# A change to a kernel

A Trainium2 kernel in raw Bass. Each change is traced through the code before it is run; then its result is given, and at the end why.

## The inputs

From the reference program:

~~~python
D_MODEL = 2048
BATCH = 1
SEQ = 256
DEPTH = 1
M_HEADS = 4
M_HEAD_DIM = 256
M_WIDTH = M_HEADS * M_HEAD_DIM
M_CHUNK = 64
M_CONV = 4
A_HEADS = 8
A_HEAD_DIM = 128
A_WIDTH = A_HEADS * A_HEAD_DIM
MOBA_BLOCK = 256
MOBA_TOPK = 3
Q_CHUNK = 16
REL_BUCKETS = 32
REL_MAX_DIST = 128
N_GROUPS = 4
EXP_PER_GROUP = 8
N_EXPERTS = N_GROUPS * EXP_PER_GROUP
TOP_K_IN_GROUP = 2
D_FF_EXPERT = 256
N_BRANCH = 2
RMS_EPS = 1e-6
LN_EPS = 1e-5
IN_COLS = 4 * M_WIDTH + 2 * M_HEADS + 3 * A_WIDTH + N_BRANCH * D_MODEL
kernel_name = 'hybrid_mlstm_moba_hmoe'
_drawn_inputs = setup_inputs
def setup_inputs(seed: int = 0) -> dict:
    key = jax.random.key(seed)
    ks = jax.random.split(key, 20)
    f32 = jnp.float32
    def nrm(k, shape, scale):
        return jax.random.normal(k, shape, f32) * scale
    i_bias = nrm(ks[4], (DEPTH, M_HEADS), 0.1)
    f_bias = jnp.linspace(3.0, 6.0, M_HEADS, dtype=f32)[None, :] + nrm(ks[5], (DEPTH, M_HEADS), 0.1)
    return {
        'x': nrm(ks[0], (BATCH, SEQ, D_MODEL), 1.0),
        'norm1_g': 1.0 + nrm(ks[1], (DEPTH, D_MODEL), 0.02),
        'w_in': nrm(ks[2], (DEPTH, D_MODEL, IN_COLS), D_MODEL ** -0.5),
        'conv_w': nrm(ks[3], (DEPTH, M_CONV, 2 * M_WIDTH), M_CONV ** -0.5),
        'if_bias': jnp.concatenate([i_bias, f_bias], axis=-1),
        'mnorm_g': 1.0 + nrm(ks[6], (DEPTH, M_WIDTH), 0.02),
        'w_branch_m': nrm(ks[7], (DEPTH, M_WIDTH, D_MODEL), M_WIDTH ** -0.5),
        'w_branch_a': nrm(ks[8], (DEPTH, A_WIDTH, D_MODEL), A_WIDTH ** -0.5),
        'w_out': nrm(ks[9], (DEPTH, D_MODEL, D_MODEL), D_MODEL ** -0.5),
        'rel_bias': nrm(ks[10], (REL_BUCKETS, A_HEADS), 0.5),
        'norm2_g': 1.0 + nrm(ks[11], (DEPTH, D_MODEL), 0.02),
        'w_grp': nrm(ks[12], (DEPTH, D_MODEL, N_GROUPS), D_MODEL ** -0.5),
        'b_grp': nrm(ks[13], (DEPTH, N_GROUPS), 0.01),
        'w_exp': nrm(ks[14], (DEPTH, D_MODEL, N_EXPERTS), D_MODEL ** -0.5),
        'b_exp': nrm(ks[15], (DEPTH, N_EXPERTS), 0.01),
        'w1': nrm(ks[16], (DEPTH, N_EXPERTS, D_MODEL, D_FF_EXPERT), D_MODEL ** -0.5),
        'w3': nrm(ks[17], (DEPTH, N_EXPERTS, D_MODEL, D_FF_EXPERT), D_MODEL ** -0.5),
        'w2': nrm(ks[18], (DEPTH, N_EXPERTS, D_FF_EXPERT, D_MODEL), D_FF_EXPERT ** -0.5),
        'final_g': 1.0 + nrm(ks[19], (D_MODEL,), 0.02),
    }
def setup_inputs(seed=0):
    import zlib
    import numpy as np
    out = dict(_drawn_inputs(seed))
    spreads = {}
    factors = {'mnorm_g': 3.285, 'b_grp': 4.928, 'b_exp': 11.581, 'final_g': 8.509, 'norm2_g': 2.76}
    for name, (base, spread) in spreads.items():
        noise = np.random.default_rng([zlib.crc32(name.encode()), seed]).standard_normal(out[name].shape)
        drawn = base * np.exp(spread * noise) if base else spread * noise
        out[name] = __import__('jax').numpy.asarray(drawn.astype(out[name].dtype))
    for name, factor in factors.items():
        out[name] = (out[name] * factor).astype(out[name].dtype)
    return out
~~~

## The kernel

This version passes the check below. Parts that the changes do not touch are left out, as marked.

~~~python
from contextlib import ExitStack, contextmanager
import numpy as np
import concourse.bass as bass
from concourse import mybir
F32 = mybir.dt.float32
F32R = mybir.dt.float32r
I32 = mybir.dt.int32
ALU = mybir.AluOpType
ACT = mybir.ActivationFunctionType
AX = mybir.AxisListType
ds = bass.ds
P = 128
T = 256
TT = T // P
D = 2048
DC = D // P
M_HEADS, M_DIM = 4, 256
M_WIDTH = M_HEADS * M_DIM
A_HEADS, A_DIM = 8, 128
A_WIDTH = A_HEADS * A_DIM
CONV = 4
BUCKETS, MAX_DIST = 32, 128
GROUPS, PER_GROUP = 4, 8
EXPERTS = GROUPS * PER_GROUP
FF = 256
FC = FF // P
RMS_EPS, LN_EPS = 1e-6, 1e-5
MASKED = -1e30
COL_QK, COL_V, COL_O = 0, 2 * M_WIDTH, 3 * M_WIDTH
COL_IF = 4 * M_WIDTH
COL_QA = COL_IF + 2 * M_HEADS
COL_KA, COL_VA = COL_QA + A_WIDTH, COL_QA + 2 * A_WIDTH
COL_GATES = COL_VA + A_WIDTH
UNIT = 256
HALF_K = DC // 2
RAW = 4
PAIR_HALVES = 4
UNITS_QK = 2 * M_WIDTH // UNIT
UNITS_QKA = 2 * A_WIDTH // UNIT
UNITS_VO = 2 * M_WIDTH // UNIT
UNITS_VA = A_WIDTH // UNIT
UNITS_GATES = 2 * D // UNIT
UNITS_BRANCH = D // UNIT
UNITS_OUT = D // UNIT
UNIT_QKA = UNITS_QK
UNIT_VO = UNIT_QKA + UNITS_QKA
UNIT_VA = UNIT_VO + UNITS_VO
UNIT_GATES = UNIT_VA + UNITS_VA
UNIT_BRANCH = UNIT_GATES + UNITS_GATES
UNIT_OUT = UNIT_BRANCH + UNITS_BRANCH
UNITS = UNIT_OUT + UNITS_OUT
HALVES = 2 * UNITS
SLOTS = 64
PAIRS = 2 * T
CHUNKS = T // SLOTS
GROUPS_OUT = TT * D // 512
REV = 384
G1_ROW, CONV_ROW, MN_ROW = 0, DC, DC + CONV * DC
G2_ROW = MN_ROW + M_WIDTH // P
PARAM_ROWS = G2_ROW + DC
def bucket_onehot():
    n = np.arange(T)
    half = BUCKETS // 2
    large = half + (np.log(np.maximum(n, 1).astype(np.float32) / half)
                    / np.log(MAX_DIST / half) * (BUCKETS - half)).astype(np.int32)
    bucket = np.where(n < half, n, np.minimum(large, BUCKETS - 1))[::-1]
    return (np.arange(BUCKETS)[:, None] == bucket[None, :]).astype(np.float32)
class Steps:
    def __init__(self, eng, sem):
        self.eng, self.sem, self.n, self.loops = eng, sem, 0, []
    def done(self, ins):
        ins.then_inc(self.sem, 1)
        self.n += 1
        value = self.n
        for i, per in self.loops:
            value = i * per + value
        self.eng.wait_ge(self.sem, value)
    @contextmanager
    def loop(self, start, end, per):
        entered = self.n
        with self.eng.Fori(start, end) as i:
            self.n -= start * per
            self.loops.append((i, per))
            yield i
            self.loops.pop()
            assert self.n == entered - start * per + per, (self.n - entered + start * per, per)
        self.n = entered + (end - start) * per
def layer(nc, x, norm1_g, w_in, conv_w, if_bias, mnorm_g, w_branch_m, w_branch_a, w_out, rel_bias,
          norm2_g, w_grp, b_grp, w_exp, b_exp, w1, w3, w2, final_g, onehot, out):
    ctx = ExitStack()
    with ctx:
        place = {"at": 2048, "end": 229 * 1000}
        def sb(name, shape, dt=F32, at=None):
            size = int(np.prod(shape[1:])) * 4
            where = place["at"] if at is None else at
            if at is None:
                place["at"] += (size + 31) // 32 * 32
            assert where + size <= place["end"], (name, where + size)
            return nc.alloc_sbuf_tensor_at(name, shape, dt, offset=where)
        def sem(name):
            return ctx.enter_context(nc.semaphore(name))
        KB = 1024
        AT_TOK = place["at"]
        AT_ACT = AT_TOK + 24 * KB
        AT_WRAW = AT_ACT + 32 * KB
        AT_WSPLIT = AT_WRAW + 32 * KB
        AT_GATES = AT_WSPLIT + 32 * KB
        AT_QK = AT_GATES + 32 * KB
        AT_SMALL = AT_QK + 32 * KB
# ... lines 110 to 128 left out
        ident = sb("ident", [P, P])
# ... lines 130 to 132 left out
        before = sb("before", [P, P])
# ... lines 134 to 139 left out
        AT_PHASE = place["at"]
        pick = sb("pick", [M_HEADS, M_HEADS, P])
# ... lines 142 to 148 left out
        aaT = negMT = sb("row_by_head", [M_HEADS, T])
        negM = sb("negM", [P, TT, M_HEADS])
# ... lines 151 to 154 left out
        AT_CONV = place["at"]
# ... lines 156 to 161 left out
        AT_EARLY = AT_CONV + 20 * KB
# ... lines 163 to 196 left out
        AT_SEL = place["at"]
# ... lines 198 to 206 left out
        ps = ctx.enter_context(nc.psum_tensor("ps", [P, 8, 512], F32))
        rev_dram = nc.dram_tensor("rev_dram", (A_HEADS, REV), F32, kind="Internal").ap()
# ... lines 209 to 211 left out
        rounded, split, used, acc_free = sem("rounded"), sem("split"), sem("used"), sem("acc_free")
# ... lines 213 to 224 left out
        aa_turned, aaT_ready, aa_spread, negM_ready, negM_turned, negMT_ready, mt_ready, expm_ready = (
            sem(n) for n in ("aa_turned", "aaT_ready", "aa_spread", "negM_ready", "negM_turned",
                             "negMT_ready", "mt_ready", "expm_ready"))
# ... lines 228 to 266 left out
        def group_place(g):
            return g % 4 // 2, g // 4 * 2 + g % 2
        def halves_sum(bank):
            return bank.rearrange("p (a n) -> p n a", a=2)
        def by_most(eng, experts):
            eng.wait_ge(tab_ready, 1)
            most = eng.value_load(most_i[0:1, 0:1], min_val=0, max_val=T)
            with eng.If(most < SLOTS + 1):
                experts(1)
            with eng.Else():
                experts(CHUNKS)
            eng.end_ifs()
        @contextmanager
        def passes(eng, chunks, steps=None, per=0):
            if chunks == 1:
                yield 0
            elif steps is None:
                with eng.Fori(0, chunks) as c:
                    yield c
            else:
                with steps.loop(0, chunks, per) as c:
                    yield c
# ... lines 289 to 294 left out
            def load(slot, src, half):
                if half is not None:
                    sp.wait_ge(split, half + (1 - RAW))
                sp.dma_start(wraw[:, slot], src).then_inc(raw_loaded[slot], 16)
            def pair(col, half):
                for q in range(PAIR_HALVES):
                    load(q, win_v[:, q % 2, :, ds(col + (q // 2) * UNIT, UNIT)],
                         None if half is None else half + q)
            def pairs(start, units, col, unit):
                with sp.Fori(start, units // 2) as i:
                    pair(i * (2 * UNIT) + col, i * PAIR_HALVES + 2 * unit)
# ... lines 306 to 323 left out
            def load_hidden(b, e):
                sp.dma_start(w13[b][:, 0], w1_v[:, e]).then_inc(w13_loaded[b], 16)
                sp.dma_start(w13[b][:, 1], w3_v[:, e]).then_inc(w13_loaded[b], 16)
            def load_rows(slot, e_of):
                for h in range(2):
                    cols = slice(h * (D // 2), (h + 1) * (D // 2))
                    for b in range(2):
                        sp.dma_start(w2s[b][:, slot, :, cols],
                                     w2_v[:, e_of(b), :, cols]).then_inc(w2_loaded[slot][h], 16)
# ... lines 333 to 340 left out
                def next_hidden(i):
                    for b in range(2):
                        sp.wait_ge(h_summed, i * (2 * chunks) + (2 * chunks + b))
                        load_hidden(b, ds(i * 2 + (b + 2), 1))
# ... lines 345 to 361 left out
        def _(pool):
            steps = Steps(pool, pool_s)
            for primed in (silu_done, hm_turned, ha_summed, br_lo, y_sum, y_ready, x2_ready, h_summed, mix_turned, hid_turned,
                           hid_ready, hidT_ready, mixT_ready, y_summed, ys_ready, scattered, added):
                pool.sem_inc(primed, 1)
            for m in (ident, flip, before, mask_ts, mask_st, pick):
                last = pool.memset(m[:], 0.0)
            pool.memset(upto[:], 1.0)
            pool.memset(power[:], -0.5)
            steps.done(pool.memset(ones[:], 1.0))
            def choose(m, keep, fill, base, pattern, mult):
                return pool.affine_select(out=m[:], in_=m[:], compare_op=keep, fill=fill, base=base,
                                          pattern=pattern, channel_multiplier=mult)
            choose(ident, ALU.not_equal, 1.0, 0, [[-1, P]], 1)
            choose(flip, ALU.not_equal, 1.0, -(P - 1), [[1, P]], 1)
            choose(upto, ALU.is_ge, 0.0, 0, [[1, P]], -1)
            choose(before, ALU.is_ge, 1.0, 0, [[-1, P]], 1)
            choose(mask_ts, ALU.is_ge, MASKED, 0, [[-1, P]], 1)
            choose(mask_st, ALU.is_ge, MASKED, 0, [[1, P]], -1)
            choose(pick, ALU.not_equal, 1.0, 0, [[-1, M_HEADS], [0, P]], 1).then_inc(consts, 1)
            def root(col, n, turn):
                pool.wait_ge(root_go, turn)
                pool.tensor_tensor(stat[:, col:col + n], stat[:, col:col + n], power[:, 0:n], ALU.pow).then_inc(root_done, 1)
            root(2, TT, 1)
            pool.wait_ge(acc_free, UNIT_GATES)
            with steps.loop(0, M_HEADS, 1) as i:
                pool.wait_ge(hm_turned, i + 1)
                pool.wait_ge(ha_summed, i * 2 + 1)
                pool.tensor_copy(pick_now[:], pick[:, ds(i, 1)])
                pool.tensor_copy(qk_now[:, 0:4], qk[:, ds(i * 4, 4)])
                steps.done(pool.tensor_copy(qk_now[:, 4:8], qk[:, ds(i * 4 + 16, 4)]))
                q_now = qk_now[:, 4:8].rearrange("p (a k) t -> p a k t", k=2)[:, :, 0]
                pool.tensor_copy(v_now[:, 0], tok[:, 0, :, ds(i * M_DIM, M_DIM)])
                pool.tensor_scalar(q_now, q_now, float(A_DIM) ** -0.5, None, ALU.mult)
                pool.tensor_copy(v_now[:, 1], tok[:, 2, :, ds(i * M_DIM, M_DIM)]).then_inc(staged, 1)
                root(36, 2, i + 2)
            pool.wait_ge(x2_ready, UNITS_OUT + 1)
            pool.iota(iota_e[:], pattern=[[1, EXPERTS]], base=-SLOTS, channel_multiplier=0,
                      allow_small_or_imprecise_dtypes=True)
            pool.iota(iota_s[:], pattern=[[1, PAIRS]], base=0, channel_multiplier=0,
                      allow_small_or_imprecise_dtypes=True)
            pool.iota(iota_c[:], pattern=[[SLOTS, CHUNKS], [1, SLOTS]], base=0,
                      channel_multiplier=0, allow_small_or_imprecise_dtypes=True).then_inc(iotas, 1)
            root(22, TT, M_HEADS + 2)
            for t in range(TT):
                pool.wait_ge(h2hi_ready, t + 1)
                pool.tensor_tensor(h2lo[:, t], h2n[:, t], h2hi[:, t].bitcast(F32), ALU.subtract).then_inc(h2lo_ready, 1)
            root(42, TT, M_HEADS + 3)
        @block.scalar
        def _(act):
            steps = Steps(act, act_s)
            act.dma_start(param_rows[G1_ROW:CONV_ROW], norm1_g.rearrange("(r c) -> r c", c=P)).then_inc(par_loaded, 16)
# ... lines 414 to 426 left out
            def round_half(q, turn, half):
                act.wait_ge(raw_loaded[q % RAW], turn)
                if half is not None:
                    act.wait_ge(used, half - 1)
                act.activation(wsplit[:, q % 2, :, 0], wraw[:, q % RAW], ACT.Copy).then_inc(rounded, 1)
            def round_ahead(u, unit, i, last=False):
                for q in (2 * u + 2, 2 * u + 3):
                    round_half(q, i * 16 + (16 * (unit // 2 + q // RAW) + 16),
                               i * PAIR_HALVES + (2 * unit + q))
# ... lines 436 to 448 left out
            def round_one(unit, q, i):
                round_half(q, i * 16 + (16 * (unit // 2 + q // RAW) + 16), i * PAIR_HALVES + (2 * unit + q))
            def conv_sigmoid(u, n):
                act.wait_ge(conv_ready, n + 1)
                act.wait_ge(silu_done, n + 1)
                act.activation(csig[:], conv[:, u], ACT.Sigmoid).then_inc(conv_sig, 1)
            def conv_pair(i):
                for u in range(2):
# ... lines 457 to 460 left out
                    if not (isinstance(i, int) and i > 0 and u == 1):
                        round_one(0, 2 * u + 4, i)
                    act.wait_ge(acc_free, n + 1)
                    for b in range(2):
                        last = act.activation(conv[:, u, b], pre[:, b, 0:T], ACT.Copy,
# ... lines 466 to 477 left out
            for unit, units in ((UNIT_QKA, UNITS_QKA), (UNIT_VO, UNITS_VO)):
                with act.Fori(0, units // 2) as i:
                    for u in range(2):
                        round_ahead(u, unit, i)
            act.wait_ge(acc_free, UNIT_VA)
            act.activation(tok[:, 1], tok[:, 1], ACT.Sigmoid).then_inc(o_ready, 1)
            with act.Fori(0, UNITS_VA // 2) as i:
# ... lines 485 to 488 left out
            with act.Fori(0, M_HEADS) as i:
                def ahead(q):
                    round_half(q, i * 32 + (16 * (UNIT_GATES // 2 + q // RAW) + 16),
                               i * 8 + (2 * UNIT_GATES + q))
# ... lines 493 to 512 left out
                ahead(9)
                act.wait_ge(acc_free, i * 4 + (UNIT_GATES + 4))
                act.activation(gates[:, ds(i * 8, 8)], gates[:, ds(i * 8, 8)], ACT.Sigmoid).then_inc(gate_sig, 1)
            round_one(UNIT_BRANCH, 2, 0)
            def y_round(n):
                act.wait_ge(y_sum, n + 2)
                act.activation(act_split[:, ds(n * 2, 2), 0], bsum[:, 0], ACT.Copy).then_inc(y_hi, 1)
            def branch_pair(i):
                for u in range(2):
                    round_one(UNIT_BRANCH, 2 * u + 3, i)
                    if u == 1 or not isinstance(i, int):
                        y_round(i * 2 + (u - 1))
                    round_one(UNIT_BRANCH, 2 * u + 4, i)
# ... lines 526 to 533 left out
            def x2T_copy(u, n):
                act.wait_ge(x2_turned, n + 1)
                act.activation(x2T[:, u], ps[:, u], ACT.Copy).then_inc(x2T_ready, 1)
# ... lines 537 to 609 left out
        def _(pe):
            pe.wait_ge(consts, 1)
            pe.wait_ge(par_loaded, 16 * 9)
            pe.transpose(ps[:, 7, 0:PARAM_ROWS], param_rows[:], ident[0:PARAM_ROWS, 0:PARAM_ROWS]).then_inc(param_turned, 1)
            pe.matmul(ps[0:A_HEADS, 6, 0:T], relb[:], onehot_s[:], start=True, stop=True).then_inc(rev_summed, 1)
            pe.wait_ge(param_ready, 1)
            pe.wait_ge(rev_ready, 1)
# ... lines 617 to 624 left out
            def channel_half(banks, q, first, last_half):
                w = wsplit[:, q % 2]
                for b in range(2):
                    for k in range(HALF_K):
                        a = act_of(q, k)
                        pe.matmul(banks[b], w[:, k, 0, b * P:(b + 1) * P], a, start=first and k == 0,
                                  stop=False)
                        last = pe.matmul(banks[b][:, 0:T], w[:, k, 1, b * P:(b + 1) * P], a[:, 0],
                                         start=False, stop=last_half and k == HALF_K - 1)
                last.then_inc(used, 1)
            def act_of(q, k):
                return act_split[:, (q % 2) * HALF_K + k]
            def token_half(banks, q, first, last_half, rows_half=None):
                rows_half = q % 2 if rows_half is None else rows_half
                w = wsplit[:, q % 2]
                for t in range(TT):
                    for k in range(HALF_K):
                        a = act_of(rows_half, k)
                        pe.matmul(banks[t], a[:, 0, t * P:(t + 1) * P], w[:, k], start=first and k == 0,
                                  stop=False)
                        last = pe.matmul(banks[t][:, 0:UNIT], a[:, 1, t * P:(t + 1) * P], w[:, k, 0],
                                         start=False, stop=last_half and k == HALF_K - 1)
                last.then_inc(used, 1)
            def half(kind, q, half_no, unit_no, bank=0):
                pe.wait_ge(split, half_no + 1)
                if q % 2 == 0 and unit_no is not None:
                    pe.wait_ge(acc_free, unit_no - 1)
                u = (q // 2) % 2
                kind([ps[:, bank + 2 * u], ps[:, bank + 2 * u + 1]], q, q % 2 == 0, q % 2 == 1)
            def stage_pair(kind, unit, i):
                for q in range(PAIR_HALVES):
                    half(kind, q, i * PAIR_HALVES + (2 * unit + q), i * 2 + (unit + q // 2))
            def stage(kind, unit, start, units):
                with pe.Fori(start, units // 2) as i:
                    stage_pair(kind, unit, i)
            for q in range(PAIR_HALVES):
                pe.wait_ge(bank_free, min(DC, (q + 1) * HALF_K))
                half(channel_half, q, q, None)
            stage(channel_half, 0, 1, UNITS_QK)
            pe.wait_ge(wif_ready, 1)
            for t in range(TT):
                out_if = ps[:, 4, t * 16:(t + 1) * 16]
                for k in range(DC):
                    pe.matmul(out_if, act_split[:, k, 0, t * P:(t + 1) * P], wif[:, k], start=k == 0, stop=False)
                    last = pe.matmul(out_if[:, 0:8], act_split[:, k, 1, t * P:(t + 1) * P], wif[:, k, 0],
                                     start=False, stop=k == DC - 1)
            last.then_inc(if_summed, 1)
            stage(channel_half, UNIT_QKA, 0, UNITS_QKA)
            pe.wait_ge(ls_ready, 1)
            pe.matmul(ps[:, 5, 0:4], upto[:], lst[:, 0], start=True, stop=True)
            pe.matmul(ps[:, 5, 4:8], ones[:], lst[:, 0], start=True, stop=False)
            pe.matmul(ps[:, 5, 4:8], upto[:], lst[:, 1], start=False, stop=True).then_inc(cum_summed, 1)
            stage(token_half, UNIT_VO, 0, UNITS_VO)
            pe.wait_ge(aa_ready, 1)
            for t in range(TT):
                last = pe.transpose(ps[0:M_HEADS, 6, t * P:(t + 1) * P], aa[:, t], ident[:])
            last.then_inc(aa_turned, 1)
            for i in range(UNITS_VA // 2):
                if i == 1:
                    pe.wait_ge(aaT_ready, 1)
                    for h in range(M_HEADS):
                        last = pe.matmul(ps[:, 4 + h // 2, (h % 2) * T:(h % 2 + 1) * T], pick[:, h], aaT[:],
                                         start=True, stop=True)
                    last.then_inc(aa_spread, 1)
                stage_pair(token_half, UNIT_VA, i)
            pe.wait_ge(negM_ready, 1)
            for t in range(TT):
                last = pe.transpose(ps[0:M_HEADS, 6, t * P:(t + 1) * P], negM[:, t], ident[:])
            last.then_inc(negM_turned, 1)
            pe.wait_ge(negMT_ready, 1)
            pe.wait_ge(flip_loaded, 16 * A_HEADS)
            with pe.Fori(0, M_HEADS) as i:
                def gate_half(q):
                    half(channel_half, q, i * 8 + (2 * UNIT_GATES + q), i * 4 + (UNIT_GATES + q // 2))
                gate_half(0)
                pe.wait_ge(staged, i + 1)
                pe.wait_ge(br_lo, i + 1)
                for a in range(2):
                    q_h, k_h, bias = qk_now[:, 4 + 2 * a], qk_now[:, 5 + 2 * a], bias_flipped[:, ds(i * 2 + a, 1)]
                    bank = ps[:, 4 + a]
                    pe.matmul(bank[:, 0:P], q_h[:, 0:P], k_h[:, 0:P], start=True, stop=False)
                    pe.matmul(bank[:, 0:P], flip[:], bias[:, 0, P:T], start=False, stop=True)
                    pe.matmul(bank[:, P:REV], q_h[:, P:T], k_h[:], start=True, stop=False)
                    pe.matmul(bank[:, P:REV], flip[:], bias[:, 0], start=False, stop=True).then_inc(logits, 1)
                for k in range(2):
                    pe.matmul(ps[:, 6, 0:T], qk_now[:, 2 + k, 0:P], qk_now[:, k], start=k == 0, stop=k == 1)
                for k in range(2):
                    pe.matmul(ps[:, 6, T:REV], qk_now[:, 2 + k, P:T], qk_now[:, k, P:T], start=k == 0, stop=k == 1)
                pe.matmul(ps[:, 7, 0:T], pick_now[:], negMT[:], start=True, stop=True).then_inc(scores, 1)
                for q in (1, 2, 3):
                    gate_half(q)
                for a in range(2):
                    pe.wait_ge(prob_ready, i * 2 + (a + 1))
                    for c in range(3):
                        last = pe.transpose(ps[:, 4 + a, c * P:(c + 1) * P], prob[:, a, c * P:(c + 1) * P], ident[:])
                    last.then_inc(prob_turned, 1)
                pe.wait_ge(scored_ready, i + 1)
                for t, parts in enumerate(([(0, 0)], [(1, 0), (2, 1)])):
                    for n, (c, s) in enumerate(parts):
                        s_t = scored[:, c * P:(c + 1) * P]
                        first, end = n == 0, n == len(parts) - 1
                        pe.matmul(ps[:, 6 + t, 0:M_DIM], s_t, v_now[:, 0, s], start=first, stop=end)
                    for n, (c, s) in enumerate(parts):
                        s_t = scored[:, c * P:(c + 1) * P]
                        first, end = n == 0, n == len(parts) - 1
                        last = pe.matmul(ps[:, 6 + t, M_DIM:M_DIM + 1], s_t, ones[:, 0:1], start=first, stop=end)
                last.then_inc(num_summed, 1)
                gate_half(4)
                gate_half(5)
                for a in range(2):
                    pe.wait_ge(probT_ready, i * 2 + (a + 1))
                    v_h = v_now[:, 1, :, a * P:(a + 1) * P]
                    pe.matmul(ps[:, 4 + a, 0:T], v_h[:, 0], probT[:, a, 0:T], start=True, stop=False)
                    pe.matmul(ps[:, 4 + a, P:T], v_h[:, 1], probT[:, a, T:REV], start=False, stop=True).then_inc(ha_summed, 1)
                pe.wait_ge(hm_ready, i + 1)
                for c in range(2):
                    for t in range(TT):
                        last = pe.transpose(ps[:, 6, c * T + t * P:c * T + (t + 1) * P], hm[:, t, c * P:(c + 1) * P], ident[:])
                last.then_inc(hm_turned, 1)
                gate_half(6)
                gate_half(7)
            pe.wait_ge(br_lo, M_HEADS + 1)
            with pe.Fori(0, UNITS_BRANCH // 2) as i:
                for q in range(PAIR_HALVES):
                    pe.wait_ge(split, i * PAIR_HALVES + (2 * UNIT_BRANCH + q + 1))
                    if q % 2 == 0:
                        pe.wait_ge(acc_free, i * 2 + (UNIT_BRANCH + q // 2 - 1))
                    w = wsplit[:, q % 2]
                    for b in range(2):
# ... lines 754 to 762 left out
            def turn_x2(u, n):
                pe.wait_ge(x2_ready, n + 2)
                for c in range(2):
                    for t in range(TT):
                        last = pe.transpose(ps[:, u, c * T + t * P:c * T + (t + 1) * P],
                                            x2u[:, u, t, c * P:(c + 1) * P], ident[:])
                last.then_inc(x2_turned, 1)
            def route(i, u):
                pe.wait_ge(x2T_ready, i * 2 + (u + 1))
                for t in range(TT):
                    for c in range(2):
                        last = pe.matmul(ps[:, 2 + u, ds(i * (TT * n_r) + t * n_r, n_r)], x2T[:, u, c, t * P:(t + 1) * P],
                                         wrt[:, ds(i * 4 + (2 * u + c), 1)].rearrange("p c n -> p (c n)"),
                                         start=c == 0, stop=c == 1)
                return last
            def out_pair(i):
                for u in range(2):
                    half(token_half, 2 * u, i * PAIR_HALVES + (2 * UNIT_OUT + 2 * u), i * 2 + (UNIT_OUT + u), bank=4)
                    route(i - 1, u)
                    half(token_half, 2 * u + 1, i * PAIR_HALVES + (2 * UNIT_OUT + 2 * u + 1), None, bank=4)
                    turn_x2(1 - u, i * 2 + (u - 1))
            pe.wait_ge(acc_free, UNIT_OUT - 1)
            for q in range(PAIR_HALVES):
                if q == 2:
# ... lines 787 to 802 left out
            pe.matmul(ps[:, 1, 64:96], ones[:], mk[:, 0], start=True, stop=False)
            pe.matmul(ps[:, 1, 64:96], ones[:], mk[:, 1], start=False, stop=True).then_inc(rank_summed, 1)
            pe.wait_ge(sel_ready, 1)
            pe.wait_ge(h2lo_ready, TT)
# ... lines 807 to 815 left out
            def hidden(i, s, b):
                pe.wait_ge(xe_ready, s * 2 + (b + 1))
                pe.wait_ge(w13_loaded[b], i * 32 + 32)
                pe.wait_ge(hid_ready, s * 2 + (b + 1))
                for k in range(DC):
                    for f in range(FC):
                        last = pe.matmul(
                            ps[f * SLOTS:(f + 1) * SLOTS, 0, 0:2 * P].rearrange("p (w f) -> p w f", w=2),
                            xe[:, b, k], w13[b][:, :, k, f * P:(f + 1) * P], start=k == 0, stop=k == DC - 1)
                last.then_inc(h_summed, 1)
            def turn(s, b):
                pe.wait_ge(hidT_ready, s * 2 + (b + 1))
                if b == 0:
                    pe.wait_ge(mixT_ready, s + 1)
                if b == 1:
                    pe.wait_ge(mix_ready, s + 1)
                    for t in range(TT):
                        last = pe.transpose(ps[:, 1, P + t * P:P + (t + 1) * P], mix[:, t], ident[:])
                    last.then_inc(mix_turned, 1)
                pe.wait_ge(hid_ready, s * 2 + (b + 2))
                pe.transpose(ps[:, 1, 0:P], hid[:], ident[:]).then_inc(hid_turned, 1)
            def rows(turn, s, slot):
                pe.wait_ge(hidT_ready, s * 2 + 3)
# ... lines 839 to 850 left out
            def scatter(s, groups):
                for g in groups:
                    if g % 4 == 0:
                        pe.wait_ge(ys_ready, s * 2 + (g // 4 + 2))
                        pe.wait_ge(mixT_ready, s + 2)
                    pe.wait_ge(added, s * GROUPS_OUT + max(1, g))
                    t, n = group_place(g)
                    pe.matmul(ps[:, 6 + g % 2], mixT[:, t * P:(t + 1) * P],
                              ys[:, n * 512:(n + 1) * 512], start=True, stop=True).then_inc(scattered, 1)
            def experts(chunks):
                if chunks > 1:
# ... lines 862 to 876 left out
                def pair(i, turns, slot):
                    hidden(i, i, 0)
                    scatter(i - 1, (0, 1, 2))
                    turn(i, 0)
                    hidden(i, i, 1)
                    scatter(i - 1, (3, 4, 5))
                    turn(i, 1)
                    scatter(i - 1, (6, 7))
                    rows(turns, i, slot)
# ... lines 886 to 892 left out
        def _(dve):
            steps = Steps(dve, dve_s)
            def split_half(q, half_no):
                dve.wait_ge(rounded, half_no + 1)
                dve.tensor_tensor(wsplit[:, q % 2, :, 1], wraw[:, q % RAW], wsplit[:, q % 2, :, 0].bitcast(F32),
                                  ALU.subtract).then_inc(split, 1)
            def split_ahead(u, unit, i):
                for q in (2 * u + 2, 2 * u + 3):
                    split_half(q, i * PAIR_HALVES + (2 * unit + q))
            def sum_halves(outs, banks):
                for o, bank in zip(outs, banks):
                    last = dve.tensor_reduce(o, halves_sum(bank), AX.X, ALU.add)
                last.then_inc(acc_free, 1)
            def rms(col, out_col, n, turn):
                dve.tensor_scalar(stat[:, out_col:out_col + n], stat[:, col:col + n], 1.0 / D, RMS_EPS,
                                  ALU.mult, ALU.add).then_inc(root_go, 1)
                dve.wait_ge(root_done, turn)
# ... lines 910 to 913 left out
            for t in range(TT):
                dve.tensor_scalar(xin[:, t], xin[:, t], stat[:, 2 + t:3 + t], None, ALU.mult).then_inc(normed, 1)
            dve.wait_ge(param_turned, 1)
            dve.tensor_copy(params[:], ps[:, 7, 0:PARAM_ROWS]).then_inc(param_ready, 1)
# ... lines 918 to 929 left out
            def split_one(unit, q, i):
                split_half(q, i * PAIR_HALVES + (2 * unit + q))
            def silu_conv(i, u):
                dve.wait_ge(conv_sig, i * 2 + (u + 1))
                to = (i % 2) * 8 + (i // 2) * 2 + 4 * u
                dve.tensor_tensor(qk[:, ds(to, 2)], conv[:, u], csig[:], ALU.mult).then_inc(silu_done, 1)
            def conv_pair(i, steps):
                for u in range(2):
# ... lines 938 to 947 left out
                    dve.wait_ge(first_tap, n + 1)
                    dve.wait_ge(acc_free, n + 1)
                    for j in range(1, CONV):
                        for b in range(2):
# ... lines 952 to 966 left out
            dve.scalar_tensor_tensor(lsg[:], ifg[:, :, M_HEADS:], -1.0, ifg[:, :, M_HEADS:], ALU.mult,
                                     ALU.max).then_inc(absf_ready, 1)
            dve.tensor_scalar(lst[:], ifg[:, :, M_HEADS:], 0.0, None, ALU.min)
            dve.wait_ge(expf_ready, 1)
            dve.tensor_scalar(lsg[:], lsg[:], 1.0, None, ALU.add).then_inc(onef_ready, 1)
            dve.wait_ge(lnf_ready, 1)
            dve.tensor_tensor(lst[:], lst[:], lsg[:], ALU.subtract).then_inc(ls_ready, 1)
            with dve.Fori(0, UNITS_QKA // 2) as i:
                for u in range(2):
                    split_ahead(u, UNIT_QKA, i)
                    dve.wait_ge(used, i * PAIR_HALVES + (2 * UNIT_QKA + 2 * u + 2))
                    sum_halves([qk[:, ds((i % 2) * 8 + i // 2 + (16 + 4 * u + 2 * b), 1)].rearrange("p a t -> p (a t)")
                                for b in range(2)],
                               [ps[:, 2 * u + b] for b in range(2)])
            dve.wait_ge(cum_summed, 1)
            steps.done(dve.tensor_copy(cum[:], ps[:, 5, 0:8].rearrange("p (t h) -> p t h", t=TT)))
            dve.tensor_tensor(aa[:], ifg[:, :, 0:M_HEADS], cum[:], ALU.subtract).then_inc(aa_ready, 1)
            tok_f = tok[:].rearrange("p k t n -> p (k t n)")
            def token_unit(unit, i, u, start):
                split_ahead(u, unit, i)
                dve.wait_ge(used, i * PAIR_HALVES + (2 * unit + 2 * u + 2))
                sum_halves([tok_f[:, ds(start + (t * M_WIDTH + u * UNIT), UNIT)] for t in range(TT)],
                           [ps[:, 2 * u + t] for t in range(TT)])
            with dve.Fori(0, UNITS_VO // 2) as i:
                for u in range(2):
                    token_unit(UNIT_VO, i, u, (i // 2) * (TT * M_WIDTH) + (i % 2) * (2 * UNIT))
            dve.wait_ge(aa_turned, 1)
            dve.tensor_copy(aaT[:], ps[0:M_HEADS, 6, 0:T]).then_inc(aaT_ready, 1)
            for u in range(2):
                token_unit(UNIT_VA, 0, u, 2 * TT * M_WIDTH)
            dve.wait_ge(aa_spread, 1)
            mask_2 = mask_ts[:].unsqueeze(1).to_broadcast([P, 2, P])
            for n in range(2):
                token_unit(UNIT_VA, 1, n, 2 * UNIT + 2 * TT * M_WIDTH)
                rows = ps[:, 4 + n].rearrange("p (h s) -> p h s", h=2)
                dve.tensor_tensor(prob[:, :, 0:P], rows[:, :, 0:P], mask_2, ALU.add)
                steps.done(dve.tensor_tensor(prob[:, :, P:T], rows[:, :, P:T], mask_2, ALU.add))
                dve.tensor_reduce(negM[:, 0, 2 * n:2 * n + 2], prob[:, :, 0:P], AX.X, ALU.max)
                dve.tensor_reduce(negM[:, 1, 2 * n:2 * n + 2], prob[:, :, P:T], AX.X, ALU.max)
                steps.done(dve.tensor_reduce(stat[:, 50:52], rows[:, :, 0:P], AX.X, ALU.max))
                steps.done(dve.tensor_tensor(negM[:, 1, 2 * n:2 * n + 2], negM[:, 1, 2 * n:2 * n + 2], stat[:, 50:52], ALU.max))
            dve.tensor_scalar(negM[:], negM[:], 0.0, -1.0, ALU.max, ALU.mult).then_inc(negM_ready, 1)
            dve.wait_ge(negM_ready, 1)
            dve.tensor_tensor(expm[:], cum[:], negM[:], ALU.subtract).then_inc(mt_ready, 1)
            dve.wait_ge(negM_turned, 1)
            dve.tensor_copy(negMT[:], ps[0:M_HEADS, 6, 0:T]).then_inc(negMT_ready, 1)
            dve.wait_ge(expm_ready, 1)
            dve.wait_ge(o_ready, 1)
            with steps.loop(0, M_HEADS, 9) as i:
                def ahead(q):
                    split_half(q, i * 8 + (2 * UNIT_GATES + q))
                def gate_sums(n):
                    dve.wait_ge(used, i * 8 + (2 * UNIT_GATES + 2 * n + 2))
                    sum_halves([gates[:, ds(i * 8 + (2 * n + b), 1)].rearrange("p a t -> p (a t)") for b in range(2)],
                               [ps[:, 2 * (n % 2) + b] for b in range(2)])
                ahead(2)
                dve.wait_ge(scores, i + 1)
                dve.scalar_tensor_tensor(decay[:, 0:P], ps[:, 7, 0:P], aa[:, 0, ds(i, 1)], mask_st[:], ALU.add, ALU.add)
                dve.tensor_scalar(decay[:, P:T], ps[:, 7, P:T], aa[:, 0, ds(i, 1)], None, ALU.add)
                dve.scalar_tensor_tensor(decay[:, T:REV], ps[:, 7, P:T], aa[:, 1, ds(i, 1)], mask_st[:],
                                         ALU.add, ALU.add).then_inc(decay_arg, 1)
                for a in range(2):
                    dve.wait_ge(logits, i * 2 + (a + 1))
                    dve.tensor_reduce(stat[:, 8 + 2 * a:9 + 2 * a], ps[:, 4 + a, 0:P], AX.X, ALU.max, negate=True)
                    dve.tensor_reduce(stat[:, 9 + 2 * a:10 + 2 * a], ps[:, 4 + a, P:REV], AX.X, ALU.max,
                                      negate=True).then_inc(negmax, 1)
                ahead(3)
                gate_sums(0)
                dve.wait_ge(decay_exp, i + 1)
                dve.scalar_tensor_tensor(scored[:], ps[:, 6, 0:REV], float(M_DIM) ** -0.5, decay[:],
                                         ALU.mult, ALU.mult).then_inc(scored_ready, 1)
                dve.wait_ge(prob_exp, i * 2 + 2)
                steps.done(dve.reciprocal(stat[:, 16:20], stat[:, 12:16]))
                for a in range(2):
                    dve.tensor_scalar(prob[:, a, 0:P], prob[:, a, 0:P], stat[:, 16 + 2 * a:17 + 2 * a], None, ALU.mult)
                    dve.tensor_scalar(prob[:, a, P:REV], prob[:, a, P:REV], stat[:, 17 + 2 * a:18 + 2 * a], None,
                                      ALU.mult).then_inc(prob_ready, 1)
                ahead(4)
# ... lines 1045 to 1098 left out
            def y_split(n):
                dve.wait_ge(y_hi, n + 1)
                to = act_split[:, ds(n * 2, 2)]
                dve.tensor_tensor(to[:, :, 1], bsum[:, 0], to[:, :, 0].bitcast(F32), ALU.subtract).then_inc(y_ready, 1)
            def branch_pair(i):
                for u in range(2):
# ... lines 1105 to 1109 left out
                    sum_halves([bsum[:, g, b] for g in range(2) for b in range(2)],
                               [ps[:, 4 * (1 - u) + 2 * g + b] for g in range(2) for b in range(2)])
                    dve.wait_ge(acc_free, i * 2 + (UNIT_BRANCH + u + 1))
                    if not (isinstance(i, int) and i > 0 and u == 1):
                        split_one(UNIT_BRANCH, 2 * u + 4, i)
# ... lines 1115 to 1128 left out
            def out_sums(i, u):
# ... lines 1130 to 1135 left out
                sum_halves([osum[:, t] for t in range(TT)], [ps[:, 4 + 2 * u + t] for t in range(TT)])
                dve.wait_ge(acc_free, n + (UNIT_OUT + 1))
                if not (isinstance(i, int) and i == 0):
                    dve.wait_ge(x2T_ready, n - 1)
                dve.tensor_tensor(x2u[:, u], x2[:, :, ds(i * (2 * UNIT) + u * UNIT, UNIT)], osum[:],
                                  ALU.add).then_inc(x2_ready, 1)
            def out_pair(i):
                for u in range(2):
                    split_one(UNIT_OUT, 2 * u + 3, i)
                    if isinstance(i, int):
                        split_one(UNIT_OUT, 2 * u + 4, i)
                        out_sums(i, u)
                    else:
                        out_sums(i, u)
                        split_one(UNIT_OUT, 2 * u + 4, i)
# ... lines 1151 to 1161 left out
            def by_token(row, n):
                return sc[:, row].unsqueeze(2).to_broadcast([P, TT, n])
            def first_of(chosen, values, top, n):
                iota_n = iota_e[:, 0:n].unsqueeze(1).to_broadcast([P, TT, n])
                steps.done(dve.tensor_tensor(rt[:, 1, :, 0:n], values, by_token(top, n), ALU.is_ge))
                steps.done(dve.tensor_tensor(rt[:, 1, :, 0:n], rt[:, 1, :, 0:n], iota_n, ALU.mult))
                steps.done(dve.tensor_reduce(sc[:, FIRST], rt[:, 1, :, 0:n], AX.X, ALU.min))
                steps.done(dve.tensor_tensor(chosen, iota_n, by_token(FIRST, n), ALU.is_equal))
# ... lines 1170 to 1183 left out
            steps.done(dve.tensor_reduce(sc[:, GMAX], g_log, AX.X, ALU.max))
            dve.tensor_scalar(sc[:, GNEG], sc[:, GMAX], -1.0, None, ALU.mult).then_inc(gexp_go, 1)
            first_of(rt[:, 2, :, 0:GROUPS], g_log, GMAX, GROUPS)
            steps.done(dve.tensor_scalar(rt[:, 2, :, 0:GROUPS], rt[:, 2, :, 0:GROUPS], -MASKED, MASKED, ALU.mult, ALU.add))
# ... lines 1188 to 1236 left out
            for c in range(1, DC, 2):
                dve.wait_ge(xg_summed, c + 1)
                dve.tensor_scalar(xg[:, c, 0:PAIRS], ps[:, c % 8], g2T[:, c:c + 1], None, ALU.mult).then_inc(xg_dve, 1)
            dve.wait_ge(xg_act, DC // 2)
            dve.wait_ge(xg_dve, DC // 2)
# ... lines 1242 to 1255 left out
            def silu(s, b):
                dve.wait_ge(sg_ready, s * 2 + (b + 1))
                dve.wait_ge(hid_turned, s * 2 + (b + 1))
                steps_x.done(dve.tensor_tensor(hid[:], sg[:], ps[:, 0, 0:P], ALU.mult))
                dve.tensor_tensor(hid[:], hid[:], ps[:, 0, P:2 * P], ALU.mult).then_inc(hid_ready, 1)
            def add(s, groups):
                for g in groups:
                    dve.wait_ge(scattered, s * GROUPS_OUT + (g + 2))
                    dve.wait_ge(added, s * GROUPS_OUT + 1)
                    t, n = group_place(g)
                    cols = x2[:, t, n * 512:(n + 1) * 512]
                    dve.tensor_tensor(cols, cols, ps[:, 6 + g % 2], ALU.add).then_inc(added, 1)
# ... lines 1268 to 1295 left out
            def gained(chunks, g):
                if g == 0:
                    dve.wait_ge(fing_loaded, 16)
                dve.wait_ge(added, (EXPERTS // 2 * chunks - 1) * GROUPS_OUT + g + 2)
                t, n = group_place(g)
                cols = slice(n * 512, (n + 1) * 512)
                dve.tensor_tensor(x2g[:, t, cols], x2[:, t, cols], fin_g[:, cols], ALU.mult).then_inc(x2g_ready, 1)
# ... lines 1303 to 1308 left out
            for h in range(2):
                cols = slice(h * (D // 2), (h + 1) * (D // 2))
                dve.tensor_scalar(fin[:, 1, cols], x2g[:, 1, cols], stat[:, 43:44], None, ALU.mult).then_inc(out_ready[1], 1)
_INS = ["x", "norm1_g", "w_in", "conv_w", "if_bias", "mnorm_g", "w_branch_m", "w_branch_a", "w_out", "rel_bias",
        "norm2_g", "w_grp", "b_grp", "w_exp", "b_exp", "w1", "w3", "w2", "final_g"]
def kernel(**inputs):
# ... lines 1315 to 1320 left out
    for name in _INS + ["onehot"]:
# ... lines 1322 to 1325 left out
        args.append(nc.dram_tensor(f"in_{name}_dram", a.shape, _mybir.dt.from_np(a.dtype), kind="ExternalInput").ap())
    args.append(nc.dram_tensor("out_0_dram", (T, D), F32, kind="ExternalOutput").ap())
# ... lines 1328 to 1331 left out
~~~

## The check

Each version is built for the chip and then run in the instruction-level simulator with its race detector on. The run must end, and the outputs must be finite and agree with the reference within bounds. A version can fail by a data race, a semaphore race, a deadlock, NaN or inf, wrong values, a read of memory that it has not written, or a refusal by the build. The simulator fills memory that was never written with NaN and refuses most reads of bytes that still belong to an earlier tile.

## Change 1, to the kernel above

~~~diff
--- before.py
+++ after.py
@@ -383,7 +383,7 @@
                 pool.wait_ge(root_go, turn)
                 pool.tensor_tensor(stat[:, col:col + n], stat[:, col:col + n], power[:, 0:n], ALU.pow).then_inc(root_done, 1)
             root(2, TT, 1)
-            pool.wait_ge(acc_free, UNIT_GATES)
+            pool.wait_ge(acc_free, UNIT_VO)
             with steps.loop(0, M_HEADS, 1) as i:
                 pool.wait_ge(hm_turned, i + 1)
                 pool.wait_ge(ha_summed, i * 2 + 1)
@@ -391,8 +391,10 @@
                 pool.tensor_copy(qk_now[:, 0:4], qk[:, ds(i * 4, 4)])
                 steps.done(pool.tensor_copy(qk_now[:, 4:8], qk[:, ds(i * 4 + 16, 4)]))
                 q_now = qk_now[:, 4:8].rearrange("p (a k) t -> p a k t", k=2)[:, :, 0]
+                pool.tensor_scalar(q_now, q_now, float(A_DIM) ** -0.5, None, ALU.mult)
+                pool.wait_ge(acc_free, UNIT_VA)
                 pool.tensor_copy(v_now[:, 0], tok[:, 0, :, ds(i * M_DIM, M_DIM)])
-                pool.tensor_scalar(q_now, q_now, float(A_DIM) ** -0.5, None, ALU.mult)
+                pool.wait_ge(acc_free, UNIT_GATES)
                 pool.tensor_copy(v_now[:, 1], tok[:, 2, :, ds(i * M_DIM, M_DIM)]).then_inc(staged, 1)
                 root(36, 2, i + 2)
             pool.wait_ge(x2_ready, UNITS_OUT + 1)
@@ -674,24 +676,22 @@
             pe.matmul(ps[:, 5, 0:4], upto[:], lst[:, 0], start=True, stop=True)
             pe.matmul(ps[:, 5, 4:8], ones[:], lst[:, 0], start=True, stop=False)
             pe.matmul(ps[:, 5, 4:8], upto[:], lst[:, 1], start=False, stop=True).then_inc(cum_summed, 1)
-            stage(token_half, UNIT_VO, 0, UNITS_VO)
+            stage(token_half, UNIT_VO, 0, UNITS_VO - 2)
             pe.wait_ge(aa_ready, 1)
             for t in range(TT):
                 last = pe.transpose(ps[0:M_HEADS, 6, t * P:(t + 1) * P], aa[:, t], ident[:])
             last.then_inc(aa_turned, 1)
-            for i in range(UNITS_VA // 2):
-                if i == 1:
-                    pe.wait_ge(aaT_ready, 1)
-                    for h in range(M_HEADS):
-                        last = pe.matmul(ps[:, 4 + h // 2, (h % 2) * T:(h % 2 + 1) * T], pick[:, h], aaT[:],
-                                         start=True, stop=True)
-                    last.then_inc(aa_spread, 1)
-                stage_pair(token_half, UNIT_VA, i)
+            stage_pair(token_half, UNIT_VO, UNITS_VO // 2 - 1)
+            pe.wait_ge(aaT_ready, 1)
+            for h in range(M_HEADS):
+                last = pe.matmul(ps[:, 4 + h // 2, (h % 2) * T:(h % 2 + 1) * T], pick[:, h], aaT[:],
+                                 start=True, stop=True)
+            last.then_inc(aa_spread, 1)
+            stage(token_half, UNIT_VA, 0, UNITS_VA)
             pe.wait_ge(negM_ready, 1)
             for t in range(TT):
-                last = pe.transpose(ps[0:M_HEADS, 6, t * P:(t + 1) * P], negM[:, t], ident[:])
+                last = pe.transpose(ps[0:M_HEADS, 7, t * P:(t + 1) * P], negM[:, t], ident[:])
             last.then_inc(negM_turned, 1)
-            pe.wait_ge(negMT_ready, 1)
             pe.wait_ge(flip_loaded, 16 * A_HEADS)
             with pe.Fori(0, M_HEADS) as i:
                 def gate_half(q):
@@ -710,6 +710,7 @@
                     pe.matmul(ps[:, 6, 0:T], qk_now[:, 2 + k, 0:P], qk_now[:, k], start=k == 0, stop=k == 1)
                 for k in range(2):
                     pe.matmul(ps[:, 6, T:REV], qk_now[:, 2 + k, P:T], qk_now[:, k, P:T], start=k == 0, stop=k == 1)
+                pe.wait_ge(negMT_ready, 1)
                 pe.matmul(ps[:, 7, 0:T], pick_now[:], negMT[:], start=True, stop=True).then_inc(scores, 1)
                 for q in (1, 2, 3):
                     gate_half(q)
@@ -987,17 +988,19 @@
                 dve.wait_ge(used, i * PAIR_HALVES + (2 * unit + 2 * u + 2))
                 sum_halves([tok_f[:, ds(start + (t * M_WIDTH + u * UNIT), UNIT)] for t in range(TT)],
                            [ps[:, 2 * u + t] for t in range(TT)])
-            with dve.Fori(0, UNITS_VO // 2) as i:
+            def vo_pair(i):
                 for u in range(2):
                     token_unit(UNIT_VO, i, u, (i // 2) * (TT * M_WIDTH) + (i % 2) * (2 * UNIT))
+            with dve.Fori(0, UNITS_VO // 2 - 1) as i:
+                vo_pair(i)
             dve.wait_ge(aa_turned, 1)
             dve.tensor_copy(aaT[:], ps[0:M_HEADS, 6, 0:T]).then_inc(aaT_ready, 1)
-            for u in range(2):
-                token_unit(UNIT_VA, 0, u, 2 * TT * M_WIDTH)
+            vo_pair(UNITS_VO // 2 - 1)
+            token_unit(UNIT_VA, 0, 0, 2 * TT * M_WIDTH)
             dve.wait_ge(aa_spread, 1)
             mask_2 = mask_ts[:].unsqueeze(1).to_broadcast([P, 2, P])
             for n in range(2):
-                token_unit(UNIT_VA, 1, n, 2 * UNIT + 2 * TT * M_WIDTH)
+                token_unit(UNIT_VA, n, 1 - n, n * 2 * UNIT + 2 * TT * M_WIDTH)
                 rows = ps[:, 4 + n].rearrange("p (h s) -> p h s", h=2)
                 dve.tensor_tensor(prob[:, :, 0:P], rows[:, :, 0:P], mask_2, ALU.add)
                 steps.done(dve.tensor_tensor(prob[:, :, P:T], rows[:, :, P:T], mask_2, ALU.add))
@@ -1008,8 +1011,9 @@
             dve.tensor_scalar(negM[:], negM[:], 0.0, -1.0, ALU.max, ALU.mult).then_inc(negM_ready, 1)
             dve.wait_ge(negM_ready, 1)
             dve.tensor_tensor(expm[:], cum[:], negM[:], ALU.subtract).then_inc(mt_ready, 1)
+            token_unit(UNIT_VA, 1, 1, 2 * UNIT + 2 * TT * M_WIDTH)
             dve.wait_ge(negM_turned, 1)
-            dve.tensor_copy(negMT[:], ps[0:M_HEADS, 6, 0:T]).then_inc(negMT_ready, 1)
+            dve.tensor_copy(negMT[:], ps[0:M_HEADS, 7, 0:T]).then_inc(negMT_ready, 1)
             dve.wait_ge(expm_ready, 1)
             dve.wait_ge(o_ready, 1)
             with steps.loop(0, M_HEADS, 9) as i:
~~~

### Trace

1. Hunks in order.
 - Pool, before the loop: the `acc_free` wait goes from `UNIT_GATES` to `UNIT_VO`.
 - Pool, in the loop: the `q_now` scaling moves up; waits on `UNIT_VA` and `UNIT_GATES` go before the two `v_now` copies.
 - PE: the VO stage is cut to `UNITS_VO - 2`, the `aa` transposes (bank 6) go before the last VO pair, the `aaT` spread (banks 4, 5) goes before all VA units, the `negM` transposes go to bank 7, and the `negMT_ready` wait moves into the head loop.
 - DVE: the VO loop has three trips, then the `aaT` copy, then `vo_pair(3)`. VA unit sums are spread around the `rows` work and the `negMT` copy reads bank 7.

2. Constants: `UNIT_QKA`=8, `UNIT_VO`=16, `UNIT_VA`=24, `UNIT_GATES`=28. Each unit has two halves; `acc_free` gains 1 per unit at this stage.

3. Unit sequence on PE. `stage(token_half, UNIT_VO, 0, 6)` has trips 0, 1, 2: units 16 to 21. `stage_pair(..., 3)` has half numbers 3*4+32+q = 44..47 and unit numbers 22, 23. `stage(token_half, UNIT_VA, 0, 4)` has halves 48..55, units 24..27. No unit is skipped or repeated.

4. Unit sequence on DVE. Three trips sum 16..21. `vo_pair(3)` waits `used` at 12+32+2=46, then 48, with start (3//2)*2048 + (3%2)*512 = 2560, plus 256 for u=1. These are the fourth pair's columns of `tok[:, 1]`. `token_unit(UNIT_VA, 0, 0, 4096)` waits `used` 50. In the loop n=0 gives `(0, 1, 4096)`: `used` 52, column 4096+256. n=1 gives `(1, 0, 4608)`: `used` 54, column 4608. The last call `(1, 1, 4608)` waits 56, column 4864. So units 24, 25, 26, 27 are summed in order, to the right columns, from banks 2u and 2u+1.

5. Could the split ahead run dry? `split_ahead` in trip 2, u=1 makes halves 8+32+4=44 and 45, what PE needs for unit 22. `vo_pair(3)` makes 46, 47, then 48, 49. The VA calls make 50,51; 52,53; 54,55; 56,57. `gate_half(0)` asks `split` ≥ 57, supplied by the last call. Order of splits is unchanged, so `split` values still name the same halves.

6. Is there a cycle around `aa_turned`? DVE waits it after summing unit 21. PE reaches the transposes after unit 21's matmuls and waits only `aa_ready`, which DVE raised before VO. Then PE's unit 22 needs `split` 45 (given in trip 2) and `acc_free` ≥ 21, reached by unit 20's sum. DVE copies `aaT`, then goes on to 46 and 47. PE's `aaT_ready` wait after unit 23 is met by a copy issued before `vo_pair(3)`. No cycle.

7. Around `aa_spread`: DVE waits it after unit 24's sum, while PE raises it before unit 24. PE then runs VA without any wait on the `rows` work except `acc_free`: unit 27 asks `acc_free` ≥ 26, from unit 25's sum in n=0. Closed.

8. Around `negM_ready` and `negM_turned`: PE asks for `negM_ready` after unit 27; DVE raises it after unit 26's sum. PE's unit 27 needs `split` 55 and 56, made by the call `(1, 0)` before `negM`. DVE's last call needs `rounded` 58, whose Scalar rounding asks `used` ≥ 56, unit 27's second half. PE can supply that. The Scalar's VA body (485 to 488) is not shown; if it waits `mt_ready`, that is raised before DVE's last call, so that order also runs. DVE then waits `negM_turned`, which PE can reach.

9. Banks 4 and 5. The spread overwrites the `cum` sums in bank 5: DVE read them in `steps.done(dve.tensor_copy(cum[:]...` before `aa_ready`, which PE has waited. The gate head's `logits` matmuls overwrite banks 4 and 5 with PE having waited `negM_ready`; the last `rows` reduce sits in a `steps.done` before that increment. Unit matmuls use banks 0..3, so they meet no reader of 4 and 5.

10. Bank 6. The `aa` transposes are read by the `aaT` copy. The next PE write there is the `scores` matmul of head 0, after `aaT_ready`. With `negM` moved out, nothing is left in bank 6 for DVE to read while PE writes it. Here the moved wait matters: without bank 7, head 0's bank 6 matmuls would meet the `negMT` copy.

11. Bank 7. The transposes write `ps[0:M_HEADS, 7, 0:T]`, and `negMT[:]` is copied from it. PE issues head 0's banks 0, 1, 4, 5, 6 work meanwhile, all other banks, so the PSUM collision rule of the Trainium skill's PSUM page is respected. The next PE write to bank 7 is the `pick_now` matmul, directly after `pe.wait_ge(negMT_ready, 1)`. The earlier reader, `params` copy, raised `param_ready`, waited by PE at the start. In heads 1 to 3 the wait is already met, and the `decay` readers of bank 7 are ordered as before through `scored_ready`.

12. `negMT` and `aaT` are one buffer. DVE overwrites it after `aa_spread`, so all four spread matmuls have read it, and the `pick_now` matmul reads it after `negMT_ready`. Legal operand shapes are those of the old lines.

13. Could the moved wait deadlock head 0? `gate_half(0)` needs `split` 57 and `acc_free` ≥ 27. `staged` needs Pool's `acc_free` ≥ 28, from DVE's last VA call, which precedes the `negM_turned` wait. DVE copies `negMT` before waiting on `expm_ready`, `o_ready` or `scores`. `o_ready` needs `acc_free` ≥ 24 only. Closed.

14. Pool's early reads. `qk_now` copies read `qk` blocks 0..15 and 16..31. Blocks from 16 are written by the QKA sums, units 8..15; `acc_free` ≥ 16 means unit 15 is summed. The blocks below come from `silu_conv`, and no silu call appears in or after the QKA loop on DVE, so its queue has them before those sums; the Vector queue is strict FIFO. The tail of the conv code is left out.

15. `v_now[:, 0]` reads `tok[:, 0]`, complete at unit 19; the wait is 24. `v_now[:, 1]` reads `tok[:, 2]`, complete at unit 27; the wait is 28. The `q_now` scaling follows the `steps.done` of the copy it changes, and the later `staged` increment still ends the group. One `steps.done` per trip matches `per`=1. In heads 1 to 3 `acc_free` is past 28 and `hm_turned`, `ha_summed` guard reuse.

16. Does the early write to `qk_now` or `pick_now` land on live bytes? Their offsets are left out. The conv buffers and `wif` are finished by unit 16: PE reads `wif` before QKA. Whether anything live in units 16..27 shares those bytes cannot be settled from the printed lines. `prob` is likewise written one unit earlier, still after all VO units.

17. Weighing: counts, order, banks and the aliased row buffer all close. The riskiest new access is PE's head 0 work running beside the `negMT` copy, closed by bank 7 and `pe.wait_ge(negMT_ready, 1)` before the bank 7 matmul. The residual doubt is the unseen placement of `qk_now`. The forecast is a pass.

Verdict before the run: it passes the check (chance of passing: 82 in 100).

### Result

The version passed the check.

## Why change 1 passed

A near version failed with a data race:

~~~text
PsumBankConflict: PSUM bank conflict (core 0): PE WRITE(ps) and the earlier DVE READ(ps) both use PSUM bank 6, partitions 0-31, and nothing orders them: the earlier instruction is DVE instruction #218 and engine PE is only synchronized with DVE instructions through #217.
Prior Instruction I-5109 : DVE TensorCopy wait:S[negM_turned]>=1 out=[dt.float32@row_by_head_88_set:[[256, 4], [1, 256]]] in=[dt.float32@ps_set+3072:[[4096, 4], [1, 256]]]  update:S[negMT_ready]++1
[cut]
~~~

From that version to this one:

~~~diff
--- before.py
+++ after.py
@@ -691,5 +691,5 @@
             pe.wait_ge(negM_ready, 1)
             for t in range(TT):
-                last = pe.transpose(ps[0:M_HEADS, 6, t * P:(t + 1) * P], negM[:, t], ident[:])
+                last = pe.transpose(ps[0:M_HEADS, 7, t * P:(t + 1) * P], negM[:, t], ident[:])
             last.then_inc(negM_turned, 1)
             pe.wait_ge(flip_loaded, 16 * A_HEADS)
@@ -1014,5 +1014,5 @@
             token_unit(UNIT_VA, 1, 1, 2 * UNIT + 2 * TT * M_WIDTH)
             dve.wait_ge(negM_turned, 1)
-            dve.tensor_copy(negMT[:], ps[0:M_HEADS, 6, 0:T]).then_inc(negMT_ready, 1)
+            dve.tensor_copy(negMT[:], ps[0:M_HEADS, 7, 0:T]).then_inc(negMT_ready, 1)
             dve.wait_ge(expm_ready, 1)
             dve.wait_ge(o_ready, 1)
~~~

The riskiest place is head 0. PE used to wait on `negMT_ready` before entering the head loop. That wait now stands just before the `pick_now` matmul, after the matmuls into `ps[:, 6, 0:T]` and `ps[:, 6, T:REV]`. DVE's copy into `negMT` may therefore still be reading PSUM while those matmuls write.

In the near version the copy read bank 6. The message names the `TensorCopy` into `row_by_head` that waits on `negM_turned`, with source `ps_set+3072`, which is 6 * 512. PE was synchronized with DVE only through #217, and the copy is #218. The PE instruction is not named; likely it is the first head 0 matmul into bank 6.

Here the `negM` transposes and `dve.tensor_copy(negMT[:], ps[0:M_HEADS, 7, 0:T])` use bank 7. Before the moved wait PE writes only banks 0, 1, 4, 5 and 6. The next PE write to bank 7 follows `pe.wait_ge(negMT_ready, 1)`. In the passing kernel before the change, the earlier wait protected bank 6.

The deciding rule is that two engines may not use one PSUM bank and quadrant without order. It is in the message and on the Trainium skill's PSUM page.

On a chip. No chip run of this version is shown, and a pass in the simulator leaves that open.

The trace in hindsight. Steps 10 and 11 decided it, and step 10 named the near version's conflict.
- Step 7, "without any wait on the `rows` work except `acc_free`": unit 27 also waits `split` ≥ 55 and 56, made by call `(1, 0)`, queued after the n=0 `rows` work. Step 8 uses this.
- Step 10, "the `scores` matmul of head 0": the next bank 6 writes are the two groups into `ps[:, 6, 0:T]` and `ps[:, 6, T:REV]`. The matmul that increments `scores` writes bank 7. The order it claims still holds.

Step 13's "`o_ready` needs `acc_free` ≥ 24 only" holds in effect. Scalar's queue first rounds halves up to 49, which needs `used` ≥ 48, but DVE's sum of unit 23 already waits for that rounding and that count.

Step 11 skips the left-out lines after `rev_ready`; `bank_free` ≥ 16 at q=1 is waited before later work. Step 14 rests partly on the left-out conv tail, step 16 on unseen offsets. The pass shows no overlap that the simulator caught there.

To carry over. When a PE wait on a DVE read of PSUM is moved later, list every bank and quadrant PE writes between the old and the new place of the wait, and check that no DVE read that the wait ordered uses one of them, unless something else orders that read.
